# A change to a kernel

A Trainium2 kernel in Tile for eight cores. Each change is traced through the code before it is run; then its result is given, and at the end why.

## The inputs

From the reference program:

~~~python
D_MODEL = 2048
BATCH = 1
SEQ = 512
DEPTH = 2
SB_HEADS = 8
SB_HEAD_DIM = 128
SB_WIDTH = SB_HEADS * SB_HEAD_DIM
POOL_WINDOWS = (2, 4, 8, 16)
POOL_GROUPS = len(POOL_WINDOWS)
POOL_WIDTH = D_MODEL - SB_WIDTH
POOL_GROUP_DIM = POOL_WIDTH // POOL_GROUPS
MIX_WIDTH = SB_WIDTH + POOL_WIDTH
EVEN_IN = 4 * SB_WIDTH + 2 * POOL_WIDTH
BLOCK_Q = 128
RWKV_HEAD_DIM = 64
RWKV_HEADS = D_MODEL // RWKV_HEAD_DIM
DECAY_LORA = 96
ICLR_LORA = 96
GN_EPS = 64e-5
L2_EPS = 1e-12
LN_EPS = 1e-5
DEEPNORM_ALPHA = (2 * DEPTH) ** 0.25
DEEPNORM_BETA = (8 * DEPTH) ** -0.25
N_EVEN = (DEPTH + 1) // 2
N_ODD = DEPTH // 2
kernel_name = "hybrid_stickbreak_pool_rwkv7"
_drawn_inputs = setup_float32
def setup_float32(seed: int = 0) -> dict:
    key = jax.random.key(0)
    ks = list(jax.random.split(key, 32))
    f32 = jnp.float32
    def nrm(i, shape, scale):
        return scale * jax.random.normal(ks[i], shape, f32)
    def unif(i, shape, lo, hi):
        return jax.random.uniform(ks[i], shape, f32, lo, hi)
    D = D_MODEL
    H, N = RWKV_HEADS, RWKV_HEAD_DIM
    return {
        'x': nrm(0, (BATCH, SEQ, D), 1.0),
        'ev_w_in': nrm(1, (N_EVEN, D, EVEN_IN), D ** -0.5),
        'ev_w_pool': nrm(2, (N_EVEN, POOL_GROUPS, POOL_GROUP_DIM, POOL_GROUP_DIM), POOL_GROUP_DIM ** -0.5),
        'ev_pool_scale': 1.0 + nrm(3, (N_EVEN, POOL_WIDTH), 0.1),
        'ev_w_out': nrm(4, (N_EVEN, MIX_WIDTH, D), DEEPNORM_BETA * MIX_WIDTH ** -0.5),
        'od_mu': unif(5, (N_ODD, 6, D), 0.0, 1.0),
        'od_w_r': nrm(6, (N_ODD, D, D), D ** -0.5),
        'od_w_k': nrm(7, (N_ODD, D, D), D ** -0.5),
        'od_w_v': nrm(8, (N_ODD, D, D), D ** -0.5),
        'od_w_g': nrm(9, (N_ODD, D, D), D ** -0.5),
        'od_w0': unif(10, (N_ODD, D), -6.0, 1.0),
        'od_w1': nrm(11, (N_ODD, D, DECAY_LORA), D ** -0.5),
        'od_w2': nrm(12, (N_ODD, DECAY_LORA, D), 0.5 * DECAY_LORA ** -0.5),
        'od_a0': nrm(13, (N_ODD, D), 0.1),
        'od_a1': nrm(14, (N_ODD, D, ICLR_LORA), D ** -0.5),
        'od_a2': nrm(15, (N_ODD, ICLR_LORA, D), 0.5 * ICLR_LORA ** -0.5),
        'od_k_k': 0.85 + nrm(16, (N_ODD, D), 0.05),
        'od_k_a': 1.0 + nrm(17, (N_ODD, D), 0.05),
        'od_r_k': nrm(18, (N_ODD, H, N), 0.1),
        'od_gn_w': 1.0 + nrm(19, (N_ODD, D), 0.05),
        'od_gn_b': nrm(20, (N_ODD, D), 0.02),
        'od_w_o': nrm(21, (N_ODD, D, D), DEEPNORM_BETA * D ** -0.5),
        'ln_g': 1.0 + nrm(22, (DEPTH, D), 0.02),
        'ln_b': nrm(23, (DEPTH, D), 0.02),
    }
def setup_float32(seed=0):
    import zlib
    import numpy as np
    out = dict(_drawn_inputs(seed))
    spreads = {}
    factors = {'ev_pool_scale': 4.506,
     'od_w1': 8.0,
     'od_w2': 8.0,
     'od_a0': 8.0,
     'od_k_k': 38.881,
     'od_k_a': 6.398,
     'od_gn_w': 7.106,
     'od_gn_b': 26.939}
    for name, (base, spread) in spreads.items():
        noise = np.random.default_rng([zlib.crc32(name.encode()), seed]).standard_normal(out[name].shape)
        drawn = base * np.exp(spread * noise) if base else spread * noise
        out[name] = __import__('jax').numpy.asarray(drawn.astype(out[name].dtype))
    for name, factor in factors.items():
        out[name] = (out[name] * factor).astype(out[name].dtype)
    return out
def setup_inputs():
    return {k: jnp.asarray(v).astype(jnp.bfloat16) for k, v in setup_float32(0).items()}
~~~

## The kernel

This version passes the check below. Parts that the changes do not touch are left out, as marked.

~~~python
import math
from collections import deque
from contextlib import ExitStack
from concourse import mybir
import concourse.bass as bass
BF = mybir.dt.bfloat16
F32 = mybir.dt.float32
I32 = mybir.dt.int32
I16 = mybir.dt.int16
ACT = mybir.ActivationFunctionType
ALU = mybir.AluOpType
RG = [list(range(8))]
ALPHA = 4.0 ** 0.25
LN_EPS = 1e-5
GN_EPS = 64e-5
C0 = math.exp(-0.5) / 2.0
ds = bass.ds
CORES = ("core_a", "core_b", "hbm")
def input_shard_spec():
    spec = {
        "ev_w_pool": (None, ("core_a", "core_b"), None, "hbm"),
        "ev_pool_scale": (None, CORES),
# ... lines 23 to 36 left out
    return spec
def bc(ap, n):
    p, f = ap.shape
    return ap.unsqueeze(1).to_broadcast([p, n, f])
def kernel(tc, ins, outs):
    nc = tc.nc
    pid = nc.partition_id()
    V, S, G, T = nc.vector, nc.scalar, nc.gpsimd, nc.tensor
    with ExitStack() as es:
        cst = es.enter_context(tc.sbuf_pool(name="cst", bufs=1))
        ps = es.enter_context(tc.psum_pool(name="ps", bufs=1))
        def pt(dtype=F32, tag="ps", bufs=5):
            return ps.tile([128, 512] if dtype == F32 else [128, 1024], dtype, tag=tag, bufs=bufs, name="pst")
        def pj():
            return pt(F32, "pj", 3)
        def ag(o, i, stream):
            with tc.collective(replica_groups=RG, shared_outs=[o], sems=1, stream=stream) as cc:
                (r,) = cc.sems
                n = cc.remote_dma_broadcast_einops(o, i, remote_sem=r, repeat="R p f -> S p R f")
                cc.wait_inc(r, n, acquire=[o])
        def a2a(o, i, stream):
            with tc.collective(replica_groups=RG, shared_outs=[o], sems=1, stream=stream) as cc:
                (r,) = cc.sems
                n = cc.remote_dma_broadcast_einops(o, i, remote_sem=r, rearrange="R p S f -> S p R f")
                cc.wait_inc(r, n, acquire=[o])
        l0 = tc.sbuf_pool(name="l0", bufs=1)
        p0 = l0.__enter__()
        cnt = p0.tile([128, 16], F32, name="cnt")
        G.iota(cnt[:], pattern=[[1, 16]], base=1, channel_multiplier=0, allow_small_or_imprecise_dtypes=True)
        x = ins["x"][0]
        xr = cst.tile([128, 4, 2048], BF, tag="b0", name="xr")
        xview = x.rearrange("(a p) d -> p a d", p=128)
        win = ins["ev_w_in"][0].rearrange("(k p) n -> p k n", p=128)
        w4 = cst.tile([128, 4, 16, 128], BF, tag="b1", name="w4")
        wq, wk, wv, wga = [w4[:, i] for i in range(4)]
        wu = p0.tile([128, 16, 256], BF, name="wu")
        wgb = p0.tile([128, 16, 128], BF, name="wgb")
        grp = pid // 2
        def ldx(j):
            nc.sync.dma_start(out=xr[:, :, 512 * j:512 * j + 512], in_=xview[:, :, 512 * j:512 * j + 512])
        ldx(0)
        ldx(1)
        nc.sync.dma_start(out=wq, in_=win[:, :, ds(pid * 128, 128)])
        ldx(2)
        nc.sync.dma_start(out=wk, in_=win[:, :, ds(pid * 128 + 1024, 128)])
        ldx(3)
        nc.sync.dma_start(out=wv, in_=win[:, :, ds(pid * 128 + 2048, 128)])
        nc.sync.dma_start(out=wga, in_=win[:, :, ds(pid * 128 + 3072, 128)])
        nc.sync.dma_start(out=wu[:], in_=win[:, :, ds(grp * 256 + 4096, 256)])
        nc.sync.dma_start(out=wgb[:], in_=win[:, :, ds(pid * 128 + 5120, 128)])
        prow = cst.tile([32, 128], BF, name="prow")
        V.memset(prow[:], 0.0)
        rows = {}
        nrow = [0]
        def prm(name, src, n):
            rows[name] = nrow[0]
            nc.sync.dma_start(out=prow[nrow[0]:nrow[0] + n, :], in_=src)
            nrow[0] += n
        prm("mu", ins["od_mu"][0].rearrange("m (a f) -> (m a) f", a=2), 12)
        for nm in ["od_w0", "od_a0", "od_k_k", "od_k_a", "od_gn_w", "od_gn_b"]:
            prm(nm, ins[nm][:, :].rearrange("o (a f) -> (o a) f", a=2), 2)
        prm("od_r_k", ins["od_r_k"][0].flatten().rearrange("(a f) -> a f", a=2), 2)
        prm("g0", ins["ln_g"][0:1].rearrange("o (a f) -> (o a) f", a=2), 2)
        prm("b0", ins["ln_b"][0:1].rearrange("o (a f) -> (o a) f", a=2), 2)
        prm("ps", ins["ev_pool_scale"][0:1, :], 1)
        wpool = p0.tile([128, 2, 128], BF, name="wpool")
        nc.sync.dma_start(out=wpool[:], in_=ins["ev_w_pool"][0][0].rearrange("(i p) d -> p i d", p=128))
        gb = cst.tile([128, 2, 2, 256], BF, name="gb")
        for i, nm in enumerate(["ln_g", "ln_b"]):
            nc.sync.dma_start(out=gb[:, i, :, :], in_=ins[nm][:, :].unsqueeze(0).to_broadcast([128, 2, 256]))
        ident = cst.tile([128, 128], BF, name="ident")
        onesb = cst.tile([128, 128], BF, name="onesb")
        nones = cst.tile([128, 128], BF, name="nones")
        ntri = cst.tile([128, 128], BF, name="ntri")
# ... lines 111 to 114 left out
        xo = cst.tile([128, 4, 256], BF, name="xo")
        nc.sync.dma_start(out=xo[:], in_=xview[:, :, ds(pid * 256, 256)])
        wout = cst.tile([128, 16, 256], BF, tag="wo", name="wout")
        nc.sync.dma_start(out=wout[:], in_=ins["ev_w_out"][0].rearrange("(k p) n -> p k n", p=128))
        w1 = cst.tile([128, 2, 2, 96], BF, name="w1")
        nc.sync.dma_start(out=w1[:, 0, :, :], in_=ins["od_w1"][0].rearrange("(a p) n -> p a n", p=128))
        nc.sync.dma_start(out=w1[:, 1, :, :], in_=ins["od_a1"][0].rearrange("(a p) n -> p a n", p=128))
        w2 = cst.tile([96, 2, 256], BF, name="w2")
# ... lines 123 to 125 left out
        def ldw(eng, nm, tag=None):
            wl[nm] = cst.tile([128, 16, 256], BF, tag=tag or "t_" + nm, name="t_" + nm)
            eng.dma_start(out=wl[nm][:], in_=ins[nm][0].rearrange("(k p) n -> p k n", p=128))
        ldw(nc.sync, "od_w_k")
        tab = p0.tile([128, 8, 4], F32, name="tab")
# ... lines 131 to 135 left out
        gsel = p0.tile([128, 4], F32, name="gsel")
# ... lines 137 to 140 left out
        xT = cst.tile([128, 16, 512], BF, tag="b2", name="xT")
        def trx(kt):
            pq = pt(BF)
            for a in range(4):
                T.transpose(pq[:, 128 * a:128 * a + 128], xr[:, a, 128 * kt:128 * kt + 128], ident[:])
            if kt % 2 == 0:
                V.tensor_copy(xT[:, kt, :], pq[:, 0:512])
            else:
                S.copy(xT[:, kt, :], pq[:, 0:512])
        oq = pj()
        ok = pj()
        def qk(o, w, r):
            for kt in r:
                T.matmul(o[:], w[:, kt, :], xT[:, kt, :], start=(kt == 0), stop=(kt == 15))
# ... lines 155 to 164 left out
        qT = p0.tile([128, 512], BF, name="qT")
        S.activation(qT[:], oq[:], ACT.Copy, scale=128.0 ** -0.5)
        qk(ok, wk, range(12, 16))
        kT = p0.tile([128, 512], BF, name="kT")
        V.tensor_copy(kT[:], ok[:])
        def proj(w, c0=0):
            o = pj()
            for kt in range(16):
                T.matmul(o[:], w[:, kt, c0:c0 + 128], xT[:, kt, :], start=(kt == 0), stop=(kt == 15))
            return o
        vv = p0.tile([128, 4, 128], BF, name="vv")
        vt0 = p0.tile([128, 512], BF, name="vt0")
# ... lines 177 to 183 left out
        sp = p0.tile([128, 4, 512], BF, name="sp")
        for j in range(4):
# ... lines 186 to 190 left out
            d = sp[:, j, 128 * j:128 * j + 128]
            G.affine_select(out=d, in_=d, pattern=[[1, 128]], compare_op=ALU.is_gt, fill=0.0, base=0, channel_multiplier=-1)
        pooled = p0.tile([128, 2, 512], BF, name="pooled")
        def pool_group(i):
            uo = proj(wu, 128 * i)
            u = p0.tile([128, 512], F32, name="u")
            acc = p0.tile([128, 512], F32, name="accA")
            acc2 = p0.tile([128, 512], F32, name="accB")
            V.tensor_copy(u[:], uo[:])
            V.tensor_copy(acc[:, 0:1], u[:, 0:1])
            V.tensor_tensor(acc[:, 1:512], u[:, 1:512], u[:, 0:511], ALU.add)
            cur, nxt = acc, acc2
            for k in range(1, 4):
                sh = 2 ** k
                V.tensor_copy(nxt[:, 0:sh], cur[:, 0:sh])
                V.scalar_tensor_tensor(nxt[:, sh:512], cur[:, 0:512 - sh], gsel[:, k - 1:k], cur[:, sh:512], ALU.mult, ALU.add)
                cur, nxt = nxt, cur
            V.tensor_tensor(nxt[:, 0:16], cur[:, 0:16], cnt[:], ALU.mult)
            V.tensor_tensor(pooled[:, i, 0:16], nxt[:, 0:16], u[:, 0:16], ALU.subtract)
            V.scalar_tensor_tensor(pooled[:, i, 16:512], cur[:, 16:512], rw, u[:, 16:512], ALU.mult, ALU.subtract)
        mo = p0.tile([128, 2, 512], BF, name="mo")
        th = p0.tile([128, 512], F32, name="th")
        sg = p0.tile([128, 2, 512], F32, name="sg")
        ga = proj(wga)
        S.activation(th[:], ga[:], ACT.Tanh, scale=0.5)
        wt = p0.tile([128, 4, 512], BF, name="wt")
        for j in range(4):
            n = 512 - 128 * j
            z = zp[j]
            T.matmul(z[:, 0:n], ntri[:], sp[:, j, 128 * j:512], start=False, stop=(j == 3), skip_group_check=True)
            for j2 in range(j + 1, 4):
                T.matmul(z[:, 128 * (j2 - j):n], nones[:], sp[:, j2, 128 * j2:512], start=False, stop=(j2 == 3), skip_group_check=True)
            S.activation(wt[:, j, 128 * j:512], z[:, 0:n], ACT.Exp)
            d = wt[:, j, 128 * j:128 * j + 128]
            G.affine_select(out=d, in_=d, pattern=[[1, 128]], compare_op=ALU.is_gt, fill=0.0, base=0, channel_multiplier=-1)
        oa = pj()
        for j in range(4):
            T.matmul(oa[:, 128 * j:512], vv[:, j, :], wt[:, j, 128 * j:512], start=(j == 0), stop=(j == 3), skip_group_check=True)
        V.scalar_tensor_tensor(sg[:, 0, :], th[:], 1.0, ga[:], ALU.add, ALU.mult)
        V.scalar_tensor_tensor(mo[:, 0, :], oa[:], 0.5, sg[:, 0, :], ALU.mult, ALU.mult)
        mixT = [p0.tile([128, 8, 512], BF, name="mixT%d" % i) for i in range(2)]
        ag(mixT[0][:], mo[:, 0, :], "a")
        pool_group(0)
        pool_group(1)
        pp = pt(BF)
        T.transpose(pp[:, 0:32], prow[:], ident[0:32, 0:32])
        par = cst.tile([128, 32], F32, name="par")
        V.tensor_copy(par[:], pp[:, 0:32])
        def pc(name, j=0):
            r = rows[name] + j
            return par[:, r:r + 1]
        def mu(m, j):
            return pc("mu", 2 * m + j)
        der = cst.tile([128, 32], F32, name="der")
        nder = [0]
        def derive(name, n, *args):
            k = nder[0]
            nder[0] += n
            r = rows[name]
            V.tensor_scalar(der[:, k:k + n], par[:, r:r + n], *args)
            return [der[:, k + i:k + i + 1] for i in range(n)]
        (psh,) = derive("ps", 1, 0.5, None, ALU.mult)
        gbp = proj(wgb)
        mx = pj()
        for i in range(2):
            T.matmul(mx[:], wpool[:, i, :], pooled[:, i, :], start=(i == 0), stop=(i == 1))
        th2 = p0.tile([128, 512], F32, name="th2")
        S.activation(th2[:], gbp[:], ACT.Tanh, scale=0.5)
        V.scalar_tensor_tensor(sg[:, 1, :], th2[:], 1.0, gbp[:], ALU.add, ALU.mult)
        V.scalar_tensor_tensor(mo[:, 1, :], mx[:], psh, sg[:, 1, :], ALU.mult, ALU.mult)
        with tc.manual_schedule(engines={mybir.EngineType.Pool}):
            ag(mixT[1][:], mo[:, 1, :], "b")
            ldw(G, "od_w_v")
            ldw(G, "od_w_r")
            ldw(G, "od_w_g")
        w0h = derive("od_w0", 2, 0.5, None, ALU.mult)
        a0h = derive("od_a0", 2, 0.5, None, ALU.mult)
        kah = derive("od_k_a", 2, 0.5, None, ALU.mult)
        kac = derive("od_k_a", 2, -0.5, 1.0, ALU.mult, ALU.add)
        nkk = derive("od_k_k", 2, -0.5, None, ALU.mult)
        gwh = derive("od_gn_w", 2, 0.5, None, ALU.mult)
        gbh = derive("od_gn_b", 2, 0.5, None, ALU.mult)
        gneps = cst.tile([128, 1], F32, name="gneps")
        G.memset(gneps[:], GN_EPS)
        w1m = cst.tile([128, 2, 2, 96], BF, name="w1m")
        for i, m in enumerate([1, 4]):
            for j in range(2):
                V.tensor_scalar(w1m[:, i, j, :], w1[:, i, j, :], mu(m, j), None, ALU.mult)
        bones = cst.tile([128, 128], BF, name="bones")
        boneh = cst.tile([128, 128], BF, name="boneh")
        bonem = cst.tile([128, 128], BF, name="bonem")
        cmat = cst.tile([128, 128], BF, name="cmat")
        for t, v in ((bones, 1.0), (boneh, 0.5), (bonem, 1.0 / 64)):
            G.memset(t[:], 0.0)
            G.memset(t[0:64, 0:64], v)
            G.memset(t[64:128, 64:128], v)
        V.tensor_tensor(cmat[:], ident[:], bonem[:], ALU.subtract)
        ones32 = cst.tile([128, 128], F32, name="ones32")
        G.memset(ones32[:], 1.0)
        ip = cst.tile([128, 32], I32, name="ip")
        jf = cst.tile([128, 32], I32, name="jf")
# ... lines 292 to 294 left out
        gtl = cst.tile([128, 2, 32], F32, name="gtl")
        V.tensor_tensor(gtl[:, 0, :], ip[:], jf[:], ALU.is_gt)
        V.tensor_tensor(gtl[:, 1, :], jf[:], ip[:], ALU.is_gt)
        V.tensor_tensor(ip[:], ip[:], jf[:], ALU.bitwise_xor)
        yy = cst.tile([128, 2, 32], F32, name="yy")
        for i in range(2):
            V.tensor_tensor(yy[:, i, :], ip[:], gtl[:, i, :], ALU.mult)
        Ip = cst.tile([128, 32], BF, name="Ip")
        V.tensor_scalar(Ip[:], ip[:], 0, None, ALU.is_equal)
        mstr = cst.tile([128, 32], I16, name="mstr")
        V.tensor_scalar(mstr[:], yy[:, 1, :], 1.0, None, ALU.is_ge)
        ge = cst.tile([128, 6, 32], F32, name="ge")
        lvlL = cst.tile([128, 5, 32], I16, name="lvlL")
# ... lines 308 to 310 left out
        lvU0 = cst.tile([128, 32], I16, name="lvU0")
        V.tensor_scalar(ge[:, 0, :], yy[:, 1, :], 2.0, None, ALU.is_ge)
        V.tensor_tensor(lvU0[:], mstr[:], ge[:, 0, :], ALU.subtract)
        NTb = [cst.tile([128, 8, 128], BF, name="NTb%d" % j) for j in range(2)]
        mstrb = cst.tile([128, 32], BF, name="mstrb")
        V.tensor_copy(mstrb[:], mstr[:])
        NTp = [cst.tile([128, 8, 32], BF, name="NTp%d" % j) for j in range(2)]
        Tp = [cst.tile([128, 8, 32], BF, name="Tp%d" % j) for j in range(2)]
        TTp = [cst.tile([128, 8, 32], BF, name="TTp%d" % j) for j in range(2)]
        T11 = [cst.tile([64, 8, 64], BF, name="T11%d" % j) for j in range(2)]
        TT = [cst.tile([128, 8, 128], BF, name="TT%d" % j) for j in range(2)]
# ... lines 322 to 326 left out
        def out_proj_ln(pool, nm, phases, w, resid, stream):
            yp = [pt() for _ in range(4)]
            nph = len(phases)
            for ph, kts in enumerate(phases):
                last = ph == nph - 1
                def mm(a, i, f, k):
                    T.matmul(yp[a][:, 0:256], f(a), w[:, k, :], start=(ph == 0 and i == 0), stop=(last and i == len(kts) - 1))
                if last:
                    for a in range(4):
                        for i, (f, k) in enumerate(kts):
                            mm(a, i, f, k)
                else:
                    for i, (f, k) in enumerate(kts):
                        for a in range(4):
                            mm(a, i, f, k)
            s = pool.tile([128, 4, 256], F32, tag="lp", name=nm + "s")
            st = pool.tile([128, 8], F32, name=nm + "st")
            junk = pool.tile([128, 256], F32, name=nm + "junk")
            for a in range(4):
                V.scalar_tensor_tensor(s[:, a, :], resid[:, a, :], ALPHA, yp[a][:, 0:256], ALU.mult, ALU.add, accum_out=st[:, a:a + 1])
                S.activation(junk[:], s[:, a, :], ACT.Square, accum_out=st[:, 4 + a:5 + a])
            sta = pool.tile([128, 8, 8], F32, name=nm + "sta")
            ag(sta[:], st[:], stream)
            tot = pool.tile([128, 8], F32, name=nm + "tot")
            V.tensor_reduce(tot[:], sta[:].rearrange("p r f -> p f r"), mybir.AxisListType.X, ALU.add)
            V.tensor_scalar(tot[:], tot[:], 1.0 / 2048, None, ALU.mult)
            m2 = pool.tile([128, 4], F32, name=nm + "m2")
            V.tensor_tensor(m2[:], tot[:, 0:4], tot[:, 0:4], ALU.mult)
            V.scalar_tensor_tensor(m2[:], tot[:, 4:8], LN_EPS, m2[:], ALU.add, ALU.subtract)
            rs = pool.tile([128, 4], F32, name=nm + "rs")
            S.activation(rs[:], m2[:], ACT.Abs_reciprocal_sqrt)
            return s, tot, rs
        phases = [[((lambda a, r=r, i=i: mixT[i][:, r, 128 * a:128 * a + 128]), 8 * i + r) for r in range(8)] for i in range(2)]
        s0, tot0, rs0 = out_proj_ln(p0, "y0", phases, wout, xo, "c")
        xn = cst.tile([128, 4, 256], BF, name="xn")
        pq2 = [pt(BF) for _ in range(2)]
        for a in range(4):
            V.tensor_scalar(xn[:, a, :], s0[:, a, :], tot0[:, a:a + 1], rs0[:, a:a + 1], ALU.subtract, ALU.mult)
            for j in range(2):
                T.transpose(pq2[j][:, 128 * a:128 * a + 128], xn[:, a, 128 * j:128 * j + 128], ident[:])
        xc = cst.tile([128, 2, 512], BF, name="xc")
        xx = cst.tile([128, 2, 512], BF, name="xx")
        for j in range(2):
            S.activation(xc[:, j, :], pq2[j][:, 0:512], ACT.Identity, scale=pc("g0", j), bias=pc("b0", j))
            V.tensor_tensor(xx[:, j, 1:512], xc[:, j, 0:511], xc[:, j, 1:512], ALU.subtract)
            V.tensor_scalar(xx[:, j, 0:1], xc[:, j, 0:1], -1.0, None, ALU.mult)
        l0.__exit__(None, None, None)
        p1 = es.enter_context(tc.sbuf_pool(name="l1", bufs=1))
        lp = p1.tile([128, 8, 2, 64], F32, tag="lp", name="lp")
        V.memset(lp[96:128, :, :, :], 0.0)
        for i in range(2):
            h = pt()
            for j in range(2):
                T.matmul(h[0:96, :], w1[:, i, j, :], xc[:, j, :], start=(j == 0), stop=False)
                T.matmul(h[0:96, :], w1m[:, i, j, :], xx[:, j, :], start=False, stop=(j == 1))
            S.copy(lp[0:96, :, i, :], h[0:96, :].rearrange("p (s t) -> p s t", s=8))
        lr = cst.tile([128, 8, 128], F32, tag="lr", name="lr")
        gath = {}
        mks = {}
        def mix(nm, m):
            mk = p1.tile([128, 2, 512], BF, tag="mk", bufs=4, name="mk_" + nm)
            for j in range(2):
                V.tensor_scalar(mk[:, j, :], xx[:, j, :], mu(m, j), None, ALU.mult)
                V.tensor_tensor(mk[:, j, :], mk[:, j, :], xc[:, j, :], ALU.add)
            mks[nm] = mk
        def ag2(o, i, stream):
            with tc.collective(replica_groups=RG, shared_outs=[o], sems=2, stream=stream) as cc:
                n = [cc.remote_dma_broadcast_einops(o[:, j], i[:, j, :], remote_sem=cc.sems[j], repeat="R p f -> S p R f") for j in range(2)]
                for j in range(2):
                    cc.wait_inc(cc.sems[j], n[j], acquire=[o[:, j]])
        def mix_ag(nm, stream, tag):
            gath[nm] = cst.tile([128, 2, 8, 512], BF, tag=tag, name="g_" + nm)
            ag2(gath[nm][:], mks[nm][:], stream)
        ls = p1.tile([128, 128], F32, name="ls")
        lh = p1.tile([128, 128], BF, name="lh")
        lha = cst.tile([128, 8, 128], BF, name="lha")
        with tc.manual_schedule(engines={mybir.EngineType.Pool}):
            mix("k", 2)
            gath["k"] = cst.tile([128, 2, 8, 512], BF, tag="b0", name="g_k")
            ag(gath["k"][:, 0], mks["k"][:, 0, :], "e0")
            a2a(lr[:], lp[:].rearrange("p s i t -> p s (i t)"), "d")
            ag(gath["k"][:, 1], mks["k"][:, 1, :], "e1")
            V.tensor_reduce(ls[:], lr[:].rearrange("p r f -> p f r"), mybir.AxisListType.X, ALU.add)
            S.activation(lh[:, 0:64], ls[:, 0:64], ACT.Tanh)
            V.tensor_copy(lh[:, 64:128], ls[:, 64:128])
            mix("v", 3)
            mix("r", 0)
            mix("g", 5)
            ag(lha[:], lh[:], "d")
            mix_ag("v", "f", "b1")
            mix_ag("r", "g", "b2")
            ldw(G, "od_w_o", "wo")
            mix_ag("g", "h", "b0")
        x1r = cst.tile([128, 4, 256], F32, name="x1r")
        def lora(i, j):
            h = pt()
            T.matmul(h[:], w2[:, i, 128 * j:128 * j + 128], lha[0:96, :, 64 * i:64 * i + 64], start=True, stop=True)
            return h
        def f2(nm, dt=F32, tag=None):
            return p1.tile([128, 2, 512], dt, tag=tag or nm, name=nm)
        def c4(ap):
            return ap.rearrange("p (c t) -> p c t", c=4)
        cs = p1.tile([128, 2, 4, 129], F32, name="cs")
        ep = p1.tile([128, 2, 4, 129], F32, name="ep")
        em = f2("em")
        tha = f2("tha")
        KQ, BT, K2, RT = [f2(n, BF) for n in ("KQ", "BT", "K2", "RT")]
        V.memset(cs[:, :, :, 0:1], 0.0)
        tham, kme = f2("tham"), f2("kme")
        dg = p1.tile([128, 2, 3, 128], BF, name="dg")
        for j in range(2):
            hw = lora(0, j)
            tw = p1.tile([128, 512], F32, tag="rn%d" % j, name="tw")
            S.activation(tw[:], hw[:], ACT.Tanh, scale=0.5, bias=w0h[j])
            ha = lora(1, j)
            S.activation(tha[:, j, :], ha[:], ACT.Tanh, scale=0.5, bias=a0h[j])
            for c in range(4):
                V.tensor_tensor_scan(cs[:, j, c, 1:129], ones32[:], tw[:, 128 * c:128 * c + 128], 0.0, ALU.add, ALU.add)
            S.activation(ep[:, j, :, :], cs[:, j, :, :], ACT.Exp, scale=-C0)
            S.activation(c4(em[:, j, :]), cs[:, j, :, 1:129], ACT.Exp, scale=C0)
            V.scalar_tensor_tensor(tham[:, j, :], tha[:, j, :], 1.0, em[:, j, :], ALU.add, ALU.mult)
            km = p1.tile([128, 512], F32, tag="un%d" % j, name="km")
            S.activation(km[:], tha[:, j, :], ACT.Identity, scale=kah[j], bias=kac[j])
            V.tensor_tensor(kme[:, j, :], km[:], em[:, j, :], ALU.mult)
        for j in range(2):
            for c in range(3):
                G.tensor_scalar(dg[:, j, c, :], ident[:], ep[:, j, c, 128:129], 1.0, ALU.mult, ALU.mult)
        V.tensor_tensor(x1r[:], xn[:], bc(gb[:, 0, 0, :], 4), ALU.mult)
        V.tensor_tensor(x1r[:], x1r[:], bc(gb[:, 1, 0, :], 4), ALU.add)
        def projT(nm, j, o, r):
            w = wl["od_w_" + nm]
            g = gath[nm]
            for i in r:
                T.matmul(o[:], w[:, 2 * (i % 8) + i // 8, 128 * j:128 * j + 128], g[:, i // 8, i % 8, :], start=(i == 0), stop=(i == 15))
        kp = [pj(), pj()]
        kq2 = [p1.tile([128, 512], BF, name="kq2%d" % j) for j in range(2)]
        rn = [p1.tile([128, 512], F32, name="rn%d" % j) for j in range(2)]
        un = [p1.tile([128, 512], F32, name="un%d" % j) for j in range(2)]
        def sumsq(j):
            ss = pt()
            T.matmul(ss[:], bones[:], kq2[j][:], start=True, stop=True)
            S.activation(rn[j][:], ss[:], ACT.Abs_reciprocal_sqrt)
        def kprep(j):
            V.scalar_tensor_tensor(un[j][:], rn[j][:], 1e12, kp[j][:], ALU.min, ALU.mult)
            V.scalar_tensor_tensor(BT[:, j, :], un[j][:], nkk[j], tham[:, j, :], ALU.mult, ALU.mult)
            V.scalar_tensor_tensor(c4(KQ[:, j, :]), c4(un[j][:]), pc("od_k_k", j), ep[:, j, :, 0:128], ALU.mult, ALU.mult)
        projT("k", 0, kp[0], range(8))
        projT("k", 1, kp[1], range(8))
        projT("k", 0, kp[0], range(8, 16))
        S.activation(kq2[0][:], kp[0][:], ACT.Square, scale=pc("od_k_k", 0))
        V.tensor_tensor(K2[:, 0, :], kp[0][:], kme[:, 0, :], ALU.mult)
        sumsq(0)
        kprep(0)
        projT("k", 1, kp[1], range(8, 16))
        S.activation(kq2[1][:], kp[1][:], ACT.Square, scale=pc("od_k_k", 1))
        V.tensor_tensor(K2[:, 1, :], kp[1][:], kme[:, 1, :], ALU.mult)
        Vt = p1.tile([128, 4, 256], BF, name="Vt")
        Z = cst.tile([128, 4, 4, 128], BF, tag="lr", name="Z")
        WY = p1.tile([128, 4, 4, 128], BF, tag="lp", name="WY")
        BPt = p1.tile([128, 3, 256], BF, name="BPt")
        KPt = p1.tile([128, 3, 256], BF, name="KPt")
        vT = f2("vT", BF)
        AkT = p1.tile([128, 4, 4, 128], BF, tag="em", name="AkT")
        RbT = p1.tile([128, 4, 4, 128], BF, tag="tha", name="RbT")
        RkT = p1.tile([128, 4, 4, 129], BF, tag="cs", name="RkT")
        def vproj(j):
            o = pj()
            for i in range(4):
                projT("v", j, o, range(4 * i, 4 * i + 4))
                if i == 3:
                    S.copy(vT[:, j, :], o[:])
                yield
        def vtrans(j):
            pq = pt(BF)
            for c in range(4):
                T.transpose(pq[:, 128 * c:128 * c + 128], vT[:, j, 128 * c:128 * c + 128], ident[:])
            V.tensor_copy(Vt[:, :, 128 * j:128 * j + 128], pq[:, 0:512].rearrange("p (c d) -> p c d", c=4))
            yield
        def kqtrans(j):
            pq = pt(BF)
            for c in range(4):
                T.transpose(pq[:, 128 * c:128 * c + 128], KQ[:, j, 128 * c:128 * c + 128], ident[:])
            S.copy(Z[:, 2 * j:2 * j + 2, :, 0:64], pq[:, 0:512].rearrange("p (c q d) -> p q c d", c=4, q=2))
            yield
        def decayed(j):
            for src, dst in ((BT, BPt), (K2, KPt)):
                o = pt()
                for c in range(3):
                    T.matmul(o[:, 128 * c:128 * c + 128], src[:, j, 128 * c:128 * c + 128], dg[:, j, c, :], start=True, stop=True)
                S.copy(dst[:, :, 128 * j:128 * j + 128], o[:, 0:384].rearrange("p (c d) -> p c d", c=3))
                yield
        def score(dst, L, Rr, j, op):
            for q in range(2):
                o = pt()
                for c in range(4):
                    sl = slice(128 * c, 128 * c + 128)
                    T.matmul(o[:, sl], L[64 * q:64 * q + 64, j, sl], Rr[64 * q:64 * q + 64, j, sl], start=True, stop=True)
                d = dst[:, 2 * j + q, :, 0:128]
                S.copy(d, c4(o[:]))
                G.affine_select(out=d, in_=d, pattern=[[0, 4], [1, 128]], compare_op=op, fill=0.0, base=0, channel_multiplier=-1)
                yield
        def akv(j):
            o = pt()
            for q in range(2):
                for c in range(4):
                    T.matmul(o[:, 256 * q + 64 * c:256 * q + 64 * c + 64], AkT[:, 2 * j + q, c, :], Vt[:, c, 64 * (2 * j + q):64 * (2 * j + q) + 64], start=True, stop=True)
            S.copy(Z[:, 2 * j:2 * j + 2, :, 64:128], o[:].rearrange("p (q c d) -> p q c d", q=2, c=4))
            yield
        def rproj(j):
            o = pj()
            for i in range(4):
                projT("r", j, o, range(4 * i, 4 * i + 4))
                if i == 3:
                    V.tensor_tensor(c4(RT[:, j, :]), c4(o[:]), ep[:, j, :, 1:129], ALU.mult)
                yield
        sgl = f2("sgl", F32, "tham")
        def gproj(j):
            o = pj()
            for i in range(4):
                projT("g", j, o, range(4 * i, 4 * i + 4))
                if i == 3:
                    tg = p1.tile([128, 512], F32, tag="rn%d" % j, name="tg")
                    S.activation(tg[:], o[:], ACT.Tanh, scale=0.5)
                    V.scalar_tensor_tensor(sgl[:, j, :], tg[:], 1.0, o[:], ALU.add, ALU.mult)
                yield
        gB = f2("gB", F32, "kme")
        def bonus(j):
            rk = p1.tile([128, 512], BF, name="rk")
            V.scalar_tensor_tensor(rk[:], RT[:, j, :], pc("od_r_k", j), K2[:, j, :], ALU.mult, ALU.mult)
            o = pt()
            T.matmul(o[:], boneh[:], rk[:], start=True, stop=True)
            V.tensor_tensor(gB[:, j, :], o[:], vT[:, j, :], ALU.mult)
            yield
        def inverse(j):
            NT, Nb, Tj, TTj, Tf, t11 = NTp[j], NTb[j], Tp[j], TTp[j], TT[j], T11[j]
            NTf = p1.tile([128, 8, 128], BF, name="NTf%d" % j)
            X1 = p1.tile([128, 8, 32], BF, name="X1%d" % j)
            X6 = p1.tile([128, 8, 64], BF, name="X6%d" % j)
            sl4 = [slice(32 * b, 32 * b + 32) for b in range(4)]
            def p32(t):
                return t[:, 0:256].rearrange("p (u d) -> p u d", u=8)
            def diag():
                for s in sl4[0:2]:
                    V.tensor_copy(Tf[s, :, s], TTj[s, :, :])
                for s in sl4[2:4]:
                    S.copy(Tf[s, :, s], TTj[s, :, :])
# ... lines 573 to 624 left out
            V.tensor_copy(t11[32:64, :, 0:32], ov[32:64, :, :])
            S.copy(Tf[0:32, :, 32:64], ov[0:32, :, :])
            V.tensor_copy(Tf[64:96, :, 96:128], ov[64:96, :, :])
            yield
            o = pt()
            o6v = o[:].rearrange("p (u d) -> p u d", u=8)
            for u in range(8):
                T.matmul(o6v[64:128, u, :], NTf[0:64, u, 64:128], t11[:, u, :], start=True, stop=True)
            S.copy(X6[64:128, 0:4, :], o6v[64:128, 0:4, :])
            V.tensor_copy(X6[64:128, 4:8, :], o6v[64:128, 4:8, :])
            yield
            o = pt()
            o6v = o[:].rearrange("p (u d) -> p u d", u=8)
            for u in range(8):
                T.matmul(o6v[0:64, u, :], X6[64:128, u, :], Tf[64:128, u, 64:128], start=True, stop=True)
            S.copy(Tf[0:64, 0:4, 64:128], o6v[0:64, 0:4, :])
            V.tensor_copy(Tf[0:64, 4:8, 64:128], o6v[0:64, 4:8, :])
            yield
        Mt = p1.tile([128, 2, 2, 64], BF, name="Mt")
        Sst = p1.tile([128, 2, 4, 64], BF, name="Sst")
        QT = p1.tile([128, 2, 4, 128], BF, name="QT")
        oT = f2("oT", BF, "K2")
        mo1 = f2("mo1", BF, "RT")
        oO, oN = [None, None], [None, None]
        def hsl(h):
            return slice(64 * h, 64 * h + 64)
        def tz(j):
            for q in range(2):
                o = pt()
                for c in range(4):
                    T.matmul(o[:, 128 * c:128 * c + 128], TT[j][:, 4 * q + c, :], Z[:, 2 * j + q, c, :], start=True, stop=True)
                if q == 0:
                    S.copy(WY[:, :, 2 * j + q, :], c4(o[:]))
                else:
                    V.tensor_copy(WY[:, :, 2 * j + q, :], c4(o[:]))
                yield
        def trans(j):
            o = pt()
            for c in (1, 2):
                for q in range(2):
                    h = 2 * j + q
                    oo = o[64 * q:64 * q + 64, 64 * c:64 * c + 64]
                    T.matmul(oo, WY[:, c, h, 0:64], BPt[:, c, hsl(h)], start=True, stop=False)
                    T.matmul(oo, ident[64 * q:64 * q + 64, 64 * q:64 * q + 64], dg[64 * q:64 * q + 64, j, c, 64 * q:64 * q + 64], start=False, stop=True)
            V.tensor_copy(Mt[:, j, :, :], o[:, 64:192].rearrange("p (c d) -> p c d", c=2))
            o = pt()
            oN[j] = o
            for c in range(3):
                for q in range(2):
                    h = 2 * j + q
                    oo = o[64 * q:64 * q + 64, 64 * c:64 * c + 64]
                    T.matmul(oo, KPt[:, c, hsl(h)], Vt[:, c, hsl(h)], start=(c == 0), stop=False, skip_group_check=True)
                    T.matmul(oo, BPt[:, c, hsl(h)], WY[:, c, h, 64:128], start=False, stop=(c == 0), skip_group_check=True)
            V.tensor_copy(Sst[:, j, 1, :], o[:, 0:64])
            yield
        def qtm(j):
            o = pt()
            for c in range(1, 4):
                for q in range(2):
                    h = 2 * j + q
                    T.matmul(o[64 * q:64 * q + 64, 128 * c:128 * c + 128], WY[:, c, h, 0:64], RbT[:, h, c, :], start=True, stop=True)
            V.tensor_tensor(QT[:, j, 1:4, :], o[:, 128:512].rearrange("p (c t) -> p c t", c=3), RT[:, j, 128:512].rearrange("p (c t) -> p c t", c=3), ALU.add)
            yield
        def chain(j, c):
            o = oN[j]
            for q in range(2):
                s = slice(64 * q, 64 * q + 64)
                T.matmul(o[s, 64 * c:64 * c + 64], Mt[s, j, c - 1, :], Sst[s, j, c, :], start=False, stop=True, skip_group_check=True)
            V.tensor_copy(Sst[:, j, c + 1, :], o[:, 64 * c:64 * c + 64])
            yield
        def omain(j):
            o = pj()
            oO[j] = o
            for c in range(4):
                sl = slice(128 * c, 128 * c + 128)
                for q in range(2):
                    h = 2 * j + q
                    oo = o[64 * q:64 * q + 64, sl]
                    T.matmul(oo, Vt[:, c, hsl(h)], RkT[:, h, c, 0:128], start=(c == 0), stop=False, skip_group_check=True)
                for q in range(2):
                    h = 2 * j + q
                    oo = o[64 * q:64 * q + 64, sl]
                    T.matmul(oo, WY[:, c, h, 64:128], RbT[:, h, c, :], start=False, stop=(c == 0), skip_group_check=True)
                if c % 2:
                    yield
        def ostate(j):
            o = oO[j]
            for c in range(1, 4):
                for q in range(2):
                    s = slice(64 * q, 64 * q + 64)
                    T.matmul(o[s, 128 * c:128 * c + 128], Sst[s, j, c, :], QT[s, j, c, :], start=False, stop=True, skip_group_check=True)
            yield
        fill = deque()
        def run(*gens):
            for g in gens:
                for _ in g:
                    pass
        def pump(n):
            while n > 0 and fill:
                try:
                    next(fill[0])
                    n -= 1
                except StopIteration:
                    fill.popleft()
        sumsq(1)
        i0, i1 = inverse(0), inverse(1)
        next(i0)
        kprep(1)
        next(i0)
        next(i1)
        next(i1)
        fill.extend([kqtrans(0), kqtrans(1), score(AkT, K2, KQ, 0, ALU.is_gt), score(AkT, K2, KQ, 1, ALU.is_gt)])
        fill.extend([vproj(0), vproj(1), vtrans(0), vtrans(1), akv(0), akv(1), decayed(0), decayed(1)])
        fill.extend([rproj(0), rproj(1)])
        for j in range(2):
            fill.extend([score(RbT, BT, RT, j, ALU.is_ge), score(RkT, K2, RT, j, ALU.is_ge), bonus(j)])
        live = [i0, i1]
        while live:
            for g in list(live):
                try:
                    next(g)
                    pump(2)
                except StopIteration:
                    live.remove(g)
        pump(1000)
        fill.extend([gproj(0), gproj(1)])
        run(tz(0), tz(1))
        pump(2)
        run(trans(0), qtm(0), trans(1), qtm(1))
        for c in (1, 2):
            run(chain(0, c), chain(1, c))
            pump(2)
            run(omain(c - 1))
            pump(1)
        pump(1000)
        ogt = cst.tile([128, 2, 8, 512], BF, tag="b1", name="ogt")
        og = [ogt[:, j] for j in range(2)]
        ocp = [None, None]
        for j in range(2):
            run(ostate(j))
            S.copy(oT[:, j, :], oO[j][:])
            V.scalar_tensor_tensor(gB[:, j, :], gB[:, j, :], gbh[j], sgl[:, j, :], ALU.add, ALU.mult)
        for j in range(2):
            oc = pj()
            T.matmul(oc[:], cmat[:], oT[:, j, :], start=True, stop=True)
            o2 = p1.tile([128, 512], BF, tag="o2", bufs=2, name="o2")
            S.activation(o2[:], oc[:], ACT.Square)
            av = p1.tile([128, 512], F32, tag="un%d" % j, name="av")
            V.scalar_tensor_tensor(av[:], oc[:], gwh[j], sgl[:, j, :], ALU.mult, ALU.mult)
            vr = pj()
            T.matmul(vr[:], bonem[:], o2[:], start=True, stop=True)
            rr = p1.tile([128, 512], F32, tag="rn%d" % j, name="rr")
            S.activation(rr[:], vr[:], ACT.Abs_reciprocal_sqrt, bias=gneps[:, 0:1])
            V.tensor_tensor(av[:], av[:], rr[:], ALU.mult)
            V.tensor_tensor(mo1[:, j, :], av[:], gB[:, j, :], ALU.add)
        ag2(ogt[:], mo1[:], "i")
        phases = [[((lambda a, r=r, j=j: og[j][:, r, 128 * a:128 * a + 128]), 2 * r + j) for r in range(8)] for j in range(2)]
        s1, tot1, rs1 = out_proj_ln(p1, "y1", phases, wl["od_w_o"], x1r, "c")
        fo = p1.tile([128, 4, 256], BF, tag="KQ", name="fo")
        fa = cst.tile([128, 8, 1024], BF, tag="b2", name="fa")
        for a in range(4):
            V.tensor_scalar(s1[:, a, :], s1[:, a, :], tot1[:, a:a + 1], rs1[:, a:a + 1], ALU.subtract, ALU.mult)
            V.tensor_tensor(s1[:, a, :], s1[:, a, :], gb[:, 0, 1, :], ALU.mult)
            V.tensor_tensor(fo[:, a, :], s1[:, a, :], gb[:, 1, 1, :], ALU.add)
        ag(fa[:], fo[:].rearrange("p a f -> p (a f)"), "k")
        fav = fa[:].rearrange("p r (a f) -> p r a f", a=4)
        for a in range(4):
            nc.sync.dma_start(out=outs[0][0][128 * a:128 * a + 128, :].rearrange("(p) (r f) -> p r f", r=8), in_=fav[:, :, a, :])
~~~

## The check

Each version is built for the chip and then run in the instruction-level simulator with its race detector on. The run must end, and the outputs must be finite and agree with the reference within bounds. A version can fail by a data race, a semaphore race, a deadlock, NaN or inf, wrong values, a read of memory that it has not written, or a refusal by the build. The simulator fills memory that was never written with NaN and refuses most reads of bytes that still belong to an earlier tile. Tile gives a tile its slot at its first write; tiles of one tag take their slots in the order in which the code first writes them, while other ready work may be reordered; a deadlock over slots is found when the kernel is built.

## Change 1, to the kernel above

~~~diff
--- before.py
+++ after.py
@@ -81,8 +81,8 @@
         nc.sync.dma_start(out=wk, in_=win[:, :, ds(pid * 128 + 1024, 128)])
         ldx(3)
         nc.sync.dma_start(out=wv, in_=win[:, :, ds(pid * 128 + 2048, 128)])
+        nc.sync.dma_start(out=wu[:], in_=win[:, :, ds(grp * 256 + 4096, 256)])
         nc.sync.dma_start(out=wga, in_=win[:, :, ds(pid * 128 + 3072, 128)])
-        nc.sync.dma_start(out=wu[:], in_=win[:, :, ds(grp * 256 + 4096, 256)])
         nc.sync.dma_start(out=wgb[:], in_=win[:, :, ds(pid * 128 + 5120, 128)])
         prow = cst.tile([32, 128], BF, name="prow")
         V.memset(prow[:], 0.0)
@@ -208,11 +208,7 @@
             V.tensor_tensor(nxt[:, 0:16], cur[:, 0:16], cnt[:], ALU.mult)
             V.tensor_tensor(pooled[:, i, 0:16], nxt[:, 0:16], u[:, 0:16], ALU.subtract)
             V.scalar_tensor_tensor(pooled[:, i, 16:512], cur[:, 16:512], rw, u[:, 16:512], ALU.mult, ALU.subtract)
-        mo = p0.tile([128, 2, 512], BF, name="mo")
-        th = p0.tile([128, 512], F32, name="th")
-        sg = p0.tile([128, 2, 512], F32, name="sg")
-        ga = proj(wga)
-        S.activation(th[:], ga[:], ACT.Tanh, scale=0.5)
+        pool_group(0)
         wt = p0.tile([128, 4, 512], BF, name="wt")
         for j in range(4):
             n = 512 - 128 * j
@@ -223,6 +219,12 @@
             S.activation(wt[:, j, 128 * j:512], z[:, 0:n], ACT.Exp)
             d = wt[:, j, 128 * j:128 * j + 128]
             G.affine_select(out=d, in_=d, pattern=[[1, 128]], compare_op=ALU.is_gt, fill=0.0, base=0, channel_multiplier=-1)
+        pool_group(1)
+        mo = p0.tile([128, 2, 512], BF, name="mo")
+        th = p0.tile([128, 512], F32, name="th")
+        sg = p0.tile([128, 2, 512], F32, name="sg")
+        ga = proj(wga)
+        S.activation(th[:], ga[:], ACT.Tanh, scale=0.5)
         oa = pj()
         for j in range(4):
             T.matmul(oa[:, 128 * j:512], vv[:, j, :], wt[:, j, 128 * j:512], start=(j == 0), stop=(j == 3), skip_group_check=True)
@@ -230,8 +232,6 @@
         V.scalar_tensor_tensor(mo[:, 0, :], oa[:], 0.5, sg[:, 0, :], ALU.mult, ALU.mult)
         mixT = [p0.tile([128, 8, 512], BF, name="mixT%d" % i) for i in range(2)]
         ag(mixT[0][:], mo[:, 0, :], "a")
-        pool_group(0)
-        pool_group(1)
         pp = pt(BF)
         T.transpose(pp[:, 0:32], prow[:], ident[0:32, 0:32])
         par = cst.tile([128, 32], F32, name="par")
@@ -273,9 +273,11 @@
         gneps = cst.tile([128, 1], F32, name="gneps")
         G.memset(gneps[:], GN_EPS)
         w1m = cst.tile([128, 2, 2, 96], BF, name="w1m")
+        w1s = cst.tile([128, 2, 2, 96], BF, name="w1s")
         for i, m in enumerate([1, 4]):
             for j in range(2):
                 V.tensor_scalar(w1m[:, i, j, :], w1[:, i, j, :], mu(m, j), None, ALU.mult)
+                V.tensor_tensor(w1s[:, i, j, :], w1[:, i, j, :], w1m[:, i, j, :], ALU.subtract)
         bones = cst.tile([128, 128], BF, name="bones")
         boneh = cst.tile([128, 128], BF, name="boneh")
         bonem = cst.tile([128, 128], BF, name="bonem")
@@ -377,8 +379,8 @@
         for i in range(2):
             h = pt()
             for j in range(2):
-                T.matmul(h[0:96, :], w1[:, i, j, :], xc[:, j, :], start=(j == 0), stop=False)
-                T.matmul(h[0:96, :], w1m[:, i, j, :], xx[:, j, :], start=False, stop=(j == 1))
+                T.matmul(h[0:96, :], w1s[:, i, j, :], xc[:, j, :], start=(j == 0), stop=False, skip_group_check=True)
+                T.matmul(h[0:96, 1:512], w1m[:, i, j, :], xc[:, j, 0:511], start=False, stop=(j == 1), skip_group_check=True)
             S.copy(lp[0:96, :, i, :], h[0:96, :].rearrange("p (s t) -> p s t", s=8))
         lr = cst.tile([128, 8, 128], F32, tag="lr", name="lr")
         gath = {}
@@ -401,10 +403,10 @@
         lh = p1.tile([128, 128], BF, name="lh")
         lha = cst.tile([128, 8, 128], BF, name="lha")
         with tc.manual_schedule(engines={mybir.EngineType.Pool}):
+            a2a(lr[:], lp[:].rearrange("p s i t -> p s (i t)"), "d")
             mix("k", 2)
             gath["k"] = cst.tile([128, 2, 8, 512], BF, tag="b0", name="g_k")
             ag(gath["k"][:, 0], mks["k"][:, 0, :], "e0")
-            a2a(lr[:], lp[:].rearrange("p s i t -> p s (i t)"), "d")
             ag(gath["k"][:, 1], mks["k"][:, 1, :], "e1")
             V.tensor_reduce(ls[:], lr[:].rearrange("p r f -> p f r"), mybir.AxisListType.X, ALU.add)
             S.activation(lh[:, 0:64], ls[:, 0:64], ACT.Tanh)
@@ -446,13 +448,11 @@
             S.activation(c4(em[:, j, :]), cs[:, j, :, 1:129], ACT.Exp, scale=C0)
             V.scalar_tensor_tensor(tham[:, j, :], tha[:, j, :], 1.0, em[:, j, :], ALU.add, ALU.mult)
             km = p1.tile([128, 512], F32, tag="un%d" % j, name="km")
-            S.activation(km[:], tha[:, j, :], ACT.Identity, scale=kah[j], bias=kac[j])
+            V.tensor_scalar(km[:], tha[:, j, :], kah[j], kac[j], ALU.mult, ALU.add)
             V.tensor_tensor(kme[:, j, :], km[:], em[:, j, :], ALU.mult)
         for j in range(2):
             for c in range(3):
                 G.tensor_scalar(dg[:, j, c, :], ident[:], ep[:, j, c, 128:129], 1.0, ALU.mult, ALU.mult)
-        V.tensor_tensor(x1r[:], xn[:], bc(gb[:, 0, 0, :], 4), ALU.mult)
-        V.tensor_tensor(x1r[:], x1r[:], bc(gb[:, 1, 0, :], 4), ALU.add)
         def projT(nm, j, o, r):
             w = wl["od_w_" + nm]
             g = gath[nm]
@@ -469,7 +469,7 @@
         def kprep(j):
             V.scalar_tensor_tensor(un[j][:], rn[j][:], 1e12, kp[j][:], ALU.min, ALU.mult)
             V.scalar_tensor_tensor(BT[:, j, :], un[j][:], nkk[j], tham[:, j, :], ALU.mult, ALU.mult)
-            V.scalar_tensor_tensor(c4(KQ[:, j, :]), c4(un[j][:]), pc("od_k_k", j), ep[:, j, :, 0:128], ALU.mult, ALU.mult)
+            return V.scalar_tensor_tensor(c4(KQ[:, j, :]), c4(un[j][:]), pc("od_k_k", j), ep[:, j, :, 0:128], ALU.mult, ALU.mult)
         projT("k", 0, kp[0], range(8))
         projT("k", 1, kp[1], range(8))
         projT("k", 0, kp[0], range(8, 16))
@@ -714,57 +714,11 @@
                     s = slice(64 * q, 64 * q + 64)
                     T.matmul(o[s, 128 * c:128 * c + 128], Sst[s, j, c, :], QT[s, j, c, :], start=False, stop=True, skip_group_check=True)
             yield
-        fill = deque()
-        def run(*gens):
-            for g in gens:
-                for _ in g:
-                    pass
-        def pump(n):
-            while n > 0 and fill:
-                try:
-                    next(fill[0])
-                    n -= 1
-                except StopIteration:
-                    fill.popleft()
-        sumsq(1)
-        i0, i1 = inverse(0), inverse(1)
-        next(i0)
-        kprep(1)
-        next(i0)
-        next(i1)
-        next(i1)
-        fill.extend([kqtrans(0), kqtrans(1), score(AkT, K2, KQ, 0, ALU.is_gt), score(AkT, K2, KQ, 1, ALU.is_gt)])
-        fill.extend([vproj(0), vproj(1), vtrans(0), vtrans(1), akv(0), akv(1), decayed(0), decayed(1)])
-        fill.extend([rproj(0), rproj(1)])
-        for j in range(2):
-            fill.extend([score(RbT, BT, RT, j, ALU.is_ge), score(RkT, K2, RT, j, ALU.is_ge), bonus(j)])
-        live = [i0, i1]
-        while live:
-            for g in list(live):
-                try:
-                    next(g)
-                    pump(2)
-                except StopIteration:
-                    live.remove(g)
-        pump(1000)
-        fill.extend([gproj(0), gproj(1)])
-        run(tz(0), tz(1))
-        pump(2)
-        run(trans(0), qtm(0), trans(1), qtm(1))
-        for c in (1, 2):
-            run(chain(0, c), chain(1, c))
-            pump(2)
-            run(omain(c - 1))
-            pump(1)
-        pump(1000)
         ogt = cst.tile([128, 2, 8, 512], BF, tag="b1", name="ogt")
         og = [ogt[:, j] for j in range(2)]
-        ocp = [None, None]
-        for j in range(2):
-            run(ostate(j))
+        def gn(j):
+            V.scalar_tensor_tensor(gB[:, j, :], gB[:, j, :], gbh[j], sgl[:, j, :], ALU.add, ALU.mult)
             S.copy(oT[:, j, :], oO[j][:])
-            V.scalar_tensor_tensor(gB[:, j, :], gB[:, j, :], gbh[j], sgl[:, j, :], ALU.add, ALU.mult)
-        for j in range(2):
             oc = pj()
             T.matmul(oc[:], cmat[:], oT[:, j, :], start=True, stop=True)
             o2 = p1.tile([128, 512], BF, tag="o2", bufs=2, name="o2")
@@ -777,7 +731,30 @@
             S.activation(rr[:], vr[:], ACT.Abs_reciprocal_sqrt, bias=gneps[:, 0:1])
             V.tensor_tensor(av[:], av[:], rr[:], ALU.mult)
             V.tensor_tensor(mo1[:, j, :], av[:], gB[:, j, :], ALU.add)
-        ag2(ogt[:], mo1[:], "i")
+            ag(og[j], mo1[:, j, :], "i%d" % j)
+        def run(*gens):
+            for g in gens:
+                for _ in g:
+                    pass
+        def inter(*gens):
+            live = list(gens)
+            while live:
+                for g in list(live):
+                    try:
+                        next(g)
+                    except StopIteration:
+                        live.remove(g)
+        sumsq(1)
+        last = kprep(1)
+        with tc.issue_after(last.ins):
+            V.tensor_tensor(x1r[:], xn[:], bc(gb[:, 0, 0, :], 4), ALU.mult)
+            V.tensor_tensor(x1r[:], x1r[:], bc(gb[:, 1, 0, :], 4), ALU.add)
+        inter(inverse(0), inverse(1))
+        for j in range(2):
+            run(kqtrans(j), score(AkT, K2, KQ, j, ALU.is_gt), vproj(j), vtrans(j), akv(j), decayed(j), rproj(j),
+                score(RbT, BT, RT, j, ALU.is_ge), score(RkT, K2, RT, j, ALU.is_ge), bonus(j), tz(j), trans(j))
+            run(gproj(j), chain(j, 1), qtm(j), omain(j), chain(j, 2), ostate(j))
+            gn(j)
         phases = [[((lambda a, r=r, j=j: og[j][:, r, 128 * a:128 * a + 128]), 2 * r + j) for r in range(8)] for j in range(2)]
         s1, tot1, rs1 = out_proj_ln(p1, "y1", phases, wl["od_w_o"], x1r, "c")
         fo = p1.tile([128, 4, 256], BF, tag="KQ", name="fo")
~~~

### Trace

1. Hunks in order.
 - (a) The load of `wu` moves ahead of `wga`: two DMAs on the sync queue.
 - (b) `pool_group(0)` moves ahead of the `wt` loop, `pool_group(1)` behind it, and `ga`, `th`, `mo`, `sg` follow. PSUM tag "pj", SBUF tiles `u`, `accA`, `accB`, `pooled`.
 - (c) New `w1s` [128, 2, 2, 96] BF.
 - (d) The `h` matmuls use `w1s` and a shifted `xc`; one PSUM bank of tag "ps".
 - (e) `a2a` on stream "d" moves ahead of `mix("k", 2)`.
 - (f) `km` moves from Scalar to Vector; the `x1r` ops are taken out there.
 - (g) `kprep` returns its last instruction.
 - (h) The `fill`/`pump` schedule goes. `gn(j)` gathers half of `ogt` per j on streams "i0" and "i1", and a loop over j runs all of j=0 before j=1. Among the tags touched: "K2", "RT", "b1", "un", "rn", "ps", "pj".

2. Hunk (a). `wu` and `wga` are distinct tiles, each written by one DMA with its own source. The swap changes no address. Closed.

3. Hunk (b). Does `pool_group(0)` read anything not yet made? It reads `wu`, `xT`, `gsel`, `cnt` and `rw`. `wu`, `cnt`, `xT` and `gsel` are all allocated above; `rw` and the fills of `gsel` are in unprinted lines that precede the definition of `pool_group`. The "pj" order becomes uo0, uo1, ga, oa, gbp, mx. The reader of each uo is `V.tensor_copy(u[:], uo[:])`, which waits on nothing from a later "pj" tile. `u` for i=1 needs the release of `u` for i=0, whose last reads are inside the first `pool_group`. `ga` is read by the Tanh and the `sg` op while `oa` takes another of the 3 slots. `mo` is first written after `oa`, as needed. No cycle here.

4. Hunk (c). `w1s` takes 2·2·96·2 = 768 bytes per partition. `V.tensor_tensor(w1s..., w1..., w1m..., ALU.subtract)` follows the write of the same `w1m[:, i, j, :]`, so each slice is written before it is read. Both inputs start at partition 0, so they lie in one quadrant. Legal.

5. Hunk (d). The old sum is w1·xc + w1m·(shift − xc), with −xc in column 0. The new one is (w1 − w1m)·xc + w1m·shift, with nothing from the shift in column 0. These agree.
 For i=0, j=0: `start=True` over columns 0..511 clears the bank's bits on the written quadrants, overwrites and sets them. The `w1m` matmul on `h[0:96, 1:512]` then adds over 511 columns, matching `xc[:, j, 0:511]`. For j=1 both matmuls add. The Trainium skill's PSUM page says that a matmul without `first_mm` adds where the bit is set, and column 0 was set by the first matmul. The values come out right apart from one more bf16 rounding in `w1s`.

6. Hunk (e). `a2a` reads `lp`, fully written by the memset and `S.copy(lp[0:96, :, i, :], ...)`; the `lr` tile is created above it. Within the manual Pool order, the `a2a` waits for nothing made by `mix` or "e0". Later `ls` reads `lr` under `acquire=[o]`. Nothing waits backwards.

7. Hunks (f) and (g). `V.tensor_scalar(km[:], tha..., kah[j], kac[j], ALU.mult, ALU.add)` takes two [128, 1] fp32 scalars from `der`, of the same dtype as the engine demands, and computes the same affine. `x1r` is now written after `last`, and `out_proj_ln` reads it later; `xn` and `gb` stay alive in `cst`. The edge from `issue_after` goes forward on the Vector queue. Nothing wrong there.

8. Hunk (h), order inside one j. `trans(j)` writes `Mt`, `oN[j]` and `Sst[:, j, 1]`; `chain(j, 1)` writes Sst 2; `qtm` writes `QT`; `omain` opens `oO[j]`; `chain(j, 2)` writes Sst 3; `ostate` reads Sst 1..3 and `QT` 1..3. `gproj(j)` writes `sgl[:, j, :]`, and `bonus(j)` writes `gB[:, j, :]`. Every operand of `gn(j)` exists under its name. The dataflow within one j is complete. The bodies left out of `inverse` do not matter for what follows.

9. Hunk (h), slots across j. Which tiles reuse a slot whose earlier tile is still wanted by j=1?
 `oT = f2("oT", BF, "K2")` shares the single "K2" slot of `p1` (bufs=1). Its first write is `S.copy(oT[:, j, :], oO[j][:])` in `gn(0)`. The old code reached that copy only after `pump(1000)` had drained every K2 reader of both j.
 In the new code K2 is still read for j=1 afterwards: `score(AkT, K2, KQ, 1, ...)`, `decayed(1)`, `score(RkT, K2, RT, 1, ...)` and `bonus(1)`. K2 is released only after all its accessors, so the copy of `oT[:, 0, :]` must wait for those four.

10. Can reordering save it by running the j=1 readers first? `score(RkT, K2, RT, 1, ...)` and `bonus(1)` read `RT[:, 1, :]`. That is written by `V.tensor_tensor(c4(RT[:, j, :]), c4(o[:]), ...)` in `rproj(1)`, whose `o = pj()` comes from tag "pj".
 In code order the "pj" tiles of the loop are: vproj(0), rproj(0), gproj(0), omain(0), `oc` and `vr` of `gn(0)`, then vproj(1), rproj(1). Tiles of one tag are first written in code order. So rproj(1)'s `o` comes after `oc`, and `oc`'s first write is `T.matmul(oc[:], cmat[:], oT[:, j, :], ...)`, which reads `oT[:, 0, :]`.

11. The circle: the `oT[:, 0, :]` copy waits for the release of K2; that waits for `score(RkT, K2, RT, 1)` and `bonus(1)`; they wait for `RT[:, 1, :]`; that waits for rproj(1)'s first write in "pj"; that waits for `oc`; `oc` waits for `oT[:, 0, :]`. Every link is a data dependence, a slot or a tag order, so no schedule breaks it. A free third "pj" slot does not help, since the order of first writes is what blocks.

12. Remaining places. `mo1 = f2("mo1", BF, "RT")` has the same shape: `mo1[:, 0, :]` in `gn(0)` needs RT released, while `qtm(1)` and `bonus(1)` still read RT. By itself it holds up only the gather "i0", since `oc` and `vr` do not read `mo1`. `ogt` on tag "b1" waits for `g_v`, which `vproj(1)` still reads; that too sits behind `oc`. `sgl` on "tham" and `gB` on "kme" follow `kprep(1)` and the K2 writes, so their slots are free. `av` and `rr` on "un0" and "rn0" follow the last reads of `un[0]` and `rn[0]`.

13. Weighing. The numeric hunks hold up, and no missing producer was found. The "K2"/"pj" circle is certain on every schedule and concerns slots, so it should be met while the build schedules the kernel, before any value is computed. The forecast is a deadlock, from `oT` taking the K2 slot in `gn(0)` before the j=1 pass has read K2.

Verdict before the run: it deadlocks (chance of passing: 4 in 100).

### Result

The version deadlocked.

~~~text
concourse.bass_interp.DeadlockException: Deadlock detected!
Tile ogt_932 (needed by I-1564, InstRemoteDMABroadcastHostgenTriggerAnt from kernel.py::53) is waiting for a slot of tag 'b1' of pool 'cst' (bufs=1); all of that tag's slots are held by g_v_786.
Tile fa_1888 (needed by I-1902, InstRemoteDMABroadcastHostgenTriggerAnt from kernel.py::53) is waiting for a slot of tag 'b2' of pool 'cst' (bufs=1); all of that tag's slots are held by g_r_794.
Tile oT_930 (needed by I-1550, InstTensorCopy from kernel.py::721) is waiting for a slot of tag 'K2' of pool 'l1' (bufs=1); all of that tag's slots are held by K2_820.
If the tiles on a line above must be live at the same time, raise bufs= for their tag or give some of them another tag.
Core 0, ins I-1552, InstMatmult from kernel.py::723 deadlocked waiting for instruction I-1550, InstTensorCopy from kernel.py::721 to complete in instruction I-1552
Core 0, ins I-1554, InstActivation from kernel.py::725 deadlocked waiting for instruction I-1552, InstMatmult from kernel.py::723 to complete in instruction I-1554
Core 0, ins I-1556, InstTensorScalarPtr from kernel.py::727 deadlocked waiting for instruction I-1554, InstActivation from kernel.py::725 to complete in instruction I-1556
Core 0, ins I-1558, InstMatmult from kernel.py::729 deadlocked waiting for instruction I-1554, InstActivation from kernel.py::725 to complete in instruction I-1558
Core 0, ins I-1558, InstMatmult from kernel.py::729 deadlocked waiting for instruction I-1552, InstMatmult from kernel.py::723 to start in instruction I-1558
Core 0, ins I-1560, InstActivation from kernel.py::731 deadlocked waiting for instruction I-1558, InstMatmult from kernel.py::729 to complete in instruction I-1560
Core 0, ins I-1560, InstActivation from kernel.py::731 deadlocked waiting for instruction I-1552, InstMatmult from kernel.py::723 to start in instruction I-1560
[cut]
~~~

## Trying a fix

Steps 9 to 11 found it: `oT_930` (I-1550, line 721) waits for 'K2', held by `K2_820`, and I-1552 waits for I-1550. `oT` and `mo1` (step 12's RT reuse) need slots already dead in `gn(0)`; tag "mk" has them without new space.

~~~diff
--- before.py
+++ after.py
@@ -644,6 +644,6 @@
         Sst = p1.tile([128, 2, 4, 64], BF, name="Sst")
         QT = p1.tile([128, 2, 4, 128], BF, name="QT")
-        oT = f2("oT", BF, "K2")
-        mo1 = f2("mo1", BF, "RT")
+        oT = p1.tile([128, 2, 512], BF, tag="mk", bufs=4, name="oT")
+        mo1 = p1.tile([128, 2, 512], BF, tag="mk", bufs=4, name="mo1")
         oO, oN = [None, None], [None, None]
         def hsl(h):
~~~

The `mk` sources are finished once their gathers have sent, and `vproj(0)` and `rproj(0)` already need those gathers. Then `oc` and `vr` run, `vproj(1)` follows in "pj", and `g_v` frees 'b1' for `ogt`. Both tiles are 2 KiB, as a `mk` slot is, so no space is added. What remains is a fault hidden until now, such as ordering in the split gathers. Passing is likelier than not. Chance of passing: 77 in 100.

The patched version passed the check.

The run confirms that slots of tag "mk" break the circle; the patched version was not run on a chip. The patch cures the fault for the check and gives up no part of the change. `ogt` still takes "b1" from `g_v`, so the gather "i0" waits for `vproj(1)`. Whether `mo1` had to move was not tested alone.

## Why change 1 failed

Tag order, the rule given with the check, decides the case: the first write of `rproj(1)`'s "pj" tile comes after `oc`'s, so no reordering lets the j=1 readers of K2 go first. The kernel before the change held the same `oT` declaration; `pump(1000)` drained every K2 reader of both j before the copy. That closing link through `rproj(1)` is not in the printed part of the message; it follows from the printed code.

On a chip. The build stops while the instructions are being ordered, so no program exists and nothing reaches a chip.

The trace in hindsight. Steps 9 to 11 decided it.

Two statements need correcting. Step 2 calls `wu` and `wga` "distinct tiles"; `wga` is the slice `w4[:, 3]`, though the swap still changes no address. Step 5 says "one more bf16 rounding in `w1s`"; the old sum used rounded `w1m` and `xx`, the new one uses rounded `w1m` and `w1s`, so the number is unchanged except in column 0, where the old `xx` is an exact negation and the new sum does have one more.

The message confirms step 12's wait of `ogt` on "b1" for `g_v`. The patched version keeps that reuse and passes, so it does not stop the build alone. The message does not list `mo1` on "RT", and the patched version no longer has that reuse, so its effect alone is not run.

Step 3 rested on unprinted lines for `rw` and the fill of `gsel`; the pass shows that nothing there failed the check.

To carry over. When two interleaved passes are turned into one full pass after another, list each tile first written in the first pass into a slot whose earlier owner the second pass still reads. Such a reuse is a delay while those reads can run first, as with `ogt` on "b1". It is a deadlock when one of them waits for that first write, through data or through the first-write order of a shared tag, as with `oT` on "K2".
